# A change to a kernel

A Trainium2 kernel in Tile. Each change is traced through the code before it is run; then its result is given, and at the end why.

## The inputs

From the reference program:

~~~python
D_MODEL = 1024
BATCH = 1
SEQ = 256
DEPTH = 2
HEAD_DIM_ATTN = 64
N_HEADS_SB = 8
N_HEADS_DIL = 8
WIDTH_SB = N_HEADS_SB * HEAD_DIM_ATTN
WIDTH_DIL = N_HEADS_DIL * HEAD_DIM_ATTN
ATTN_WIDTH = WIDTH_SB + WIDTH_DIL
DIL_CONFIGS = ((128, 1), (512, 4), (2048, 16))
Q_BLOCK = 128
NUM_BUCKETS = 32
MAX_DISTANCE = 2048
N_HEADS_MLSTM = 8
HEAD_DIM_MLSTM = D_MODEL // N_HEADS_MLSTM
MLSTM_WIDTH = N_HEADS_MLSTM * HEAD_DIM_MLSTM
MLSTM_CHUNK = 128
CONV_WIDTH = 4
FORGET_BIAS_LO = 3.0
FORGET_BIAS_HI = 6.0
D_FF = 2816
N_EVEN = (DEPTH + 1) // 2
N_ODD = DEPTH // 2
EPS = 1e-6
N_EVEN_2 = (DEPTH + 1) // 2
N_ODD_2 = DEPTH // 2
HEAD_DIM = 64
NEG = -1e30
BIG = 1e30
NORM_EPS = 1e-6
N_BUCKETS = 32
MAX_DISTANCE_2 = 1024
N_BIAS_HEADS = 8
NSA_HEADS = 8
NSA_KV_HEADS = 2
NSA_GROUP = NSA_HEADS // NSA_KV_HEADS
CMP_LEN = 32
CMP_STRIDE = 16
CMP_HIDDEN = 256
SLC_BLOCK = 64
SLC_TOPN = 16
NSA_WINDOW = 512
NSA_QBLOCK = 128
MOBA_HEADS = 8
MOBA_BLOCK = 256
MOBA_TOPK = 3
MLA_HEADS = 4
def setup_inputs(seed=0):
    out = dict(first_inputs(seed))
    for name, value in second_inputs(seed + 1).items():
        if name != "x":
            out[name + "_2"] = value
    return out
def setup_inputs(seed=0):
    import zlib
    import numpy as np
    out = dict(_drawn_inputs(seed))
    spreads = {}
    factors = {'mlstm_head_g': 3.473,
     'rel_table_2': 3.129,
     'final_norm_2': 8.362,
     'norm_mix_2': 8.0,
     'norm_ffn_2': 3.498,
     'nsa_pos_k_2': 8.0,
     'nsa_pos_v_2': 8.0,
     'nsa_ck_w1_2': 4.53,
     'nsa_ck_w2_2': 5.074,
     'mla_q_norm_2': 8.0,
     'mla_kv_norm_2': 8.0,
     'mla_w_q_up_2': 3.111,
     'swa_sinks_2': 46.57}
    for name, (base, spread) in spreads.items():
        noise = np.random.default_rng([zlib.crc32(name.encode()), seed]).standard_normal(out[name].shape)
        drawn = base * np.exp(spread * noise) if base else spread * noise
        out[name] = jnp.asarray(drawn.astype(out[name].dtype))
    for name, factor in factors.items():
        out[name] = (out[name] * factor).astype(out[name].dtype)
    return out
~~~

## The kernel

This version passes the check below. Parts that the changes do not touch are left out, as marked.

~~~python
import math
from contextlib import ExitStack
import numpy as np
import concourse.bass as bass
import concourse.tile as tile
from concourse import mybir
import concourse._compat as _compat
def _warn_once_fixed(msg, *args, **kwargs):
    kwargs.pop("level", None)
_compat.warn_once_per_call_stack = _warn_once_fixed
# ... lines 11 to 16 stand in the diff
PSUM = bass.MemoryType.PSUM
T = 256
D = 1024
K = 8
FF = 2816
EPS = 1e-6
NEG = -1e30
def _bucket(dist, max_distance):
    d = np.maximum(dist, 1).astype(np.float32)
    lg = np.log((d / np.float32(16)).astype(np.float32)).astype(np.float32)
    lg = (lg / np.float32(math.log(max_distance / 16)) * np.float32(16)).astype(np.float32)
    return np.where(dist < 16, np.maximum(dist, 0), np.minimum(16 + lg.astype(np.int32), 31))
def _constants():
    c = {}
    i = np.arange(128)
    r, q = i[:, None], i[None, :]
    f = np.float32
# ... lines 34 to 40 stand in the diff
    c["c_sq"] = sq
    u = np.arange(384)
    delta = 255 - u
    oh = np.zeros((32, 2, 384), f)
    add = np.zeros((8, 2, 384), f)
    for j, md in enumerate((2048, 1024)):
        b = _bucket(np.maximum(delta, 0), md)
        oh[b, j, u] = 1.0
        oh[:, j, delta < 0] = 0.0
    cnt = ((delta <= 128).astype(int) + (delta % 4 == 0) + (delta % 16 == 0))
    with np.errstate(divide="ignore"):
        add[:, 0] = np.where((delta < 0) | (cnt == 0), NEG, np.log(np.maximum(cnt, 1)))
    add[:, 1] = np.where(delta < 0, NEG, 0.0)
    c["c_oh"] = oh
    c["c_add"] = add
    z = np.zeros((128, 256), f)
    z[np.arange(256)[None, :] > 128 + i[:, None]] = NEG
    c["c_causal"] = z
    rep = np.zeros((128, 128 + 8), f)
# ... lines 60 to 64 left out
    lc = np.zeros((128, 2, 2, 32), f)
    for j, win in enumerate((512, 128)):
        b = _bucket(np.arange(win), 1024)
        for o, q in enumerate((1, 0)):
            for p in range(128):
                n = np.bincount(b[q * 128 + p + 1:], minlength=32)
                with np.errstate(divide="ignore"):
                    lc[p, j, o] = np.where(n > 0, np.log(np.maximum(n, 1)), NEG)
    c["c_lc"] = lc
    inv = (10000.0 ** (-(np.arange(0, 64, 2, dtype=np.float32)) / np.float32(64))).astype(f)
    ang = (np.arange(T, dtype=f)[:, None] * inv[None, :]).astype(f).T
    rope = np.zeros((64, 2, T), f)
# ... lines 77 to 85 stand in the diff
    def __init__(self, ctx, tc, A):
        self.tc, self.nc, self.A, self.ctx = tc, tc.nc, A, ctx
        self.NR, self.NS = 5, 3
        self.const = ctx.enter_context(tc.tile_pool(name="const", bufs=1))
        self.raw = ctx.enter_context(tc.tile_pool(name="raw", bufs=self.NR))
        self.spl = ctx.enter_context(tc.tile_pool(name="spl", bufs=self.NS))
        self.wk = ctx.enter_context(tc.tile_pool(name="wk", bufs=1))
# ... lines 93 to 98 left out
        self.srt = None
# ... lines 100 to 104 left out
    def pump(self, defer=False):
        nc = self.nc
        if self.late:
            nc.vector.tensor_tensor(*self.late, OP.subtract)
            self.late = None
        while True:
            moved = False
            if self.n_load < len(self.queue) and self.n_load - self.n_split < self.NR:
                src, a, b = self.queue[self.n_load]
                t = self.raw.tile([128, a, b], FT, name="raw", tag="raw")
                nc.sync.dma_start(t, src)
                self.raws[self.n_load] = t
                self.n_load += 1
                moved = True
            if self.n_split < self.n_load and self.n_split - self.n_used < self.NS:
                src, a, b = self.queue[self.n_split]
                t = self.raws.pop(self.n_split)
                hi = self.spl.tile([128, a, b], FR, name="whi", tag="whi")
                lo = self.spl.tile([128, a, b], FR, name="wlo", tag="wlo")
                self.spls[self.n_split] = (hi, lo)
                self.n_split += 1
                moved = True
                if defer:
                    nc.scalar.activation(hi, t, AF.Copy)
                    self.late = lo, t, hi.bitcast(FT)
                    return
                self.split(hi, lo, t)
            if not moved:
                return
    def get(self, i=0, pump=True):
        if pump or self.late and self.n_split - 1 <= self.n_used + i:
            self.pump()
        return self.spls[self.n_used + i]
    def used(self, pump=True, defer=False):
        self.spls.pop(self.n_used)
        self.n_used += 1
        if pump:
            self.pump(defer)
    def split(self, hi, lo, x):
        self.nc.scalar.activation(hi, x, AF.Copy)
        self.nc.vector.tensor_tensor(lo, x, hi.bitcast(FT), OP.subtract)
    def mm3(self, out, w, wi, x, xi, start, stop):
        mm = self.nc.tensor.matmul
        (wh, wl), (xh, xl) = w, x
        mm(out, wh[wi], xh[xi], start=start, stop=False, skip_group_check=True)
        mm(out, wh[wi], xl[xi], start=False, stop=False, skip_group_check=True)
        mm(out, wl[wi], xh[xi], start=False, stop=stop, skip_group_check=True)
    def mm3s(self, todo, k):
        mm = self.nc.tensor.matmul
        for low in range(2):
            for out, (wh, wl), wi, (xh, xl), first in todo:
                if low:
                    mm(out, wh[:, k, wi], xl[:, k, :], start=False, stop=(k == K - 1), skip_group_check=True)
                else:
                    mm(out, wh[:, k, wi], xh[:, k, :], start=(first and k == 0), stop=False, skip_group_check=True)
                    mm(out, wl[:, k, wi], xh[:, k, :], start=False, stop=False, skip_group_check=True)
    def mm(self, out, w, x, start=True, stop=True):
        self.nc.tensor.matmul(out, w, x, start=start, stop=stop, skip_group_check=True)
    def bank(self, name="pw"):
        return self.psum.tile([128, 512], FT, name=name, tag="w", bufs=4)
# ... lines 165 to 168 left out
    def small(self, name, shape, src):
        t = self.const.tile(shape, FT, name=name)
        self.nc.gpsimd.dma_start(t, src)
        return t
    def bcast_rows(self, src, dims):
        return bass.AP(tensor=src.tensor, offset=src.offset, ap=[[0, 128]] + dims)
    def setup(self):
        nc, A, c = self.nc, self.A, self.const
# ... lines 177 to 181 left out
        ones = c.tile([128, 128], FT, name="ones")
        nc.gpsimd.memset(ones, 1.0)
        self.ones = ones
# ... lines 185 to 188 left out
        ident = c.tile([128, 128], FT, name="ident")
        nc.gpsimd.affine_select(out=ident, in_=ones, pattern=[[1, 128]], compare_op=OP.is_equal, fill=0.0, base=0,
                                channel_multiplier=-1)
        self.ident = ident
        self.x = self.wk.tile([128, K, T], FT, name="x", tag="x")
        nc.scalar.preload_act_table_set("silu_and_others")
        self.free_b = False
        return xin
    def setup_gains(self):
        nc, c = self.nc, self.const
        p = self.bank("pgain")
        nc.tensor.transpose(p[:, 0:96], self.grow, self.ident[0:96, 0:96])
# ... lines 201 to 204 left out
    def setup_late(self):
        nc, A, c = self.nc, self.A, self.const
        rows = {}
        for i, names in enumerate((("ada_b_2", "norm_mix_2", "norm_ffn_2"),
# ... lines 209 to 212 left out
            for name in names:
                v = A[name]
                m = int(np.prod(v.shape)) // 128
                nc.gpsimd.dma_start(t[n:n + m, :], bass.AP(tensor=v.tensor, offset=v.offset, ap=[[128, m], [1, 128]]))
                rows[name] = (i, n, m)
                n += m
            rows[i] = (t, n)
        csq = c.tile([128, 4, 128], FT, name="csq")
        nc.gpsimd.dma_start(csq, A["c_sq"][:, 0:4, :])
# ... lines 222 to 228 stand in the diff
        self.cw2 = c.tile([128, 2, 2, 64], FT, name="cw2")
        for i, n2 in enumerate(("nsa_ck_w2_2", "nsa_cv_w2_2")):
            nc.gpsimd.dma_start(self.cw2[:, i], A[n2][0].rearrange("(k p) d -> p k d", p=128))
# ... lines 232 to 238 stand in the diff
        for i in range(2):
            t, n = rows[i]
            p = self.bank("pprow")
            nc.tensor.transpose(p[:, 0:n], t[0:n, :], self.ident[0:n, 0:n])
# ... lines 243 to 246 left out
        self.cr = c.tile([128, 3, 128], FR, name="csr")
        nc.gpsimd.tensor_copy(self.cr[:, 0, :], self.ident)
# ... lines 249 to 253 left out
        self.gfin = cols("final_norm_2")
        self.cw = cols("mlstm_conv_w").rearrange("p (j m) -> p j m", j=4)
        self.hg = cols("mlstm_head_g")
        self.gq, self.gkv = cols("mla_q_norm_2"), cols("mla_kv_norm_2")
# ... lines 258 to 265 stand in the diff
        gain = self.nxt[0] == "gain"
        if gain:
            self.xh = self.wk.tile([128, K, T], FR, name="xnh")
            self.xl = self.wk.tile([128, K, T], FR, name="xnl")
            self.xn = (self.xh, self.xl)
        def copy(q):
            p = self.abank(q)
            for b in range(2):
                for k in range(2):
                    kk = 2 * q + k
                    nc.tensor.transpose(p[:, k * 256 + b * 128: k * 256 + b * 128 + 128],
                                        xin[:, b, kk * 128:(kk + 1) * 128], self.ident)
# ... lines 278 to 280 left out
            if gain:
                for k in range(2):
                    g = self.g[:, self.nxt[1], 2 * q + k:2 * q + k + 1]
                    nc.scalar.activation(self.xh[:, 2 * q + k, :], p[:, k * 256:(k + 1) * 256], AF.Copy, scale=g)
# ... lines 285 to 295 left out
        self.pump(True)
        for q in (2, 3):
            copy(q)
        self.pump(True)
        self.warm(9)
        for q in (2, 3):
            self.pre_low(q)
        self.pump()
        for q in range(4):
            self.square(self.x[:, 2 * q:2 * q + 2, :], q == 0, q == 3, nc.vector)
    def prepare(self):
        nc, A = self.nc, self.A
        self.strips = {}
        for j, table in ((0, A["rel_bias"]), (1, A["rel_table_2"])):
# ... lines 310 to 329 left out
            for q in range(4):
                p = self.bank("pstrip")
                self.mm(p, self.flip, f[:, 2 * q:2 * q + 2, :])
                nc.scalar.activation(s[:, 2 * q:2 * q + 2, :], p.rearrange("p (h j) -> p h j", h=2), AF.Copy)
            for i in ((0,), (1, 2))[j]:
                if i == 2:
                    nc.gpsimd.affine_select(out=s, in_=s, pattern=[[0, 8], [1, 256]], compare_op=OP.is_gt, fill=NEG,
# ... lines 337 to 341 left out
        nc, A, ap = self.nc, self.A, self.ph
# ... lines 343 to 380 left out
    def rsqrt(self, u, shape):
# ... lines 382 to 385 left out
        stt, tt = nc.vector.scalar_tensor_tensor, nc.vector.tensor_tensor
# ... lines 387 to 390 left out
        stt(t, t, 25.244674682617188, a, op0=OP.add, op1=OP.mult)
        stt(t, t, -42.85636520385742, a, op0=OP.add, op1=OP.mult)
        stt(y, t, 49.0879020690918, y, op0=OP.add, op1=OP.mult)
        return y
    def square(self, src, first, last, eng=None):
        tt = (eng or self.nc.gpsimd).tensor_tensor
# ... lines 397 to 400 left out
        sq = self.wk.tile([128, 512], FT, name="sq", bufs=2)
# ... lines 402 to 406 left out
    def r_cols(self, ps, n=D, s=None):
        v = self.wk.tile([128, 2], FT, name="st_v", bufs=2)
        self.col_sums(ps, self.sums if s is None else s, col=self.ones[:, 0:1])
# ... lines 410 to 414 left out
    def col_sums(self, ps, s, first=True, last=True, col=None):
# ... lines 416 to 419 left out
    def eps_cols(self, ps, v=None):
# ... lines 421 to 425 left out
    def r_rows(self, ps, y, name="rB"):
# ... lines 427 to 429 left out
    def pre_pair(self, q):
# ... lines 431 to 453 left out
        sq = wk.tile([128, 512], FT, name="sq", bufs=2)
# ... lines 455 to 461 left out
    def pre_low(self, q, which=0):
# ... lines 463 to 467 left out
    def pre_sums(self, q):
# ... lines 469 to 471 left out
        sq = self.sqs.pop(q)
# ... lines 473 to 485 left out
    def pre_end(self):
# ... lines 487 to 493 left out
        self.rc = self.rsqrt(self.psr[:, 0:2], [128, 2])
# ... lines 495 to 497 left out
        _, l, j, _ = self.nxt
        shift = self.mod[:, l, 24 * j:24 * j + 8]
        xg = self.xg
        for q in range(4):
# ... lines 502 to 508 left out
            for k in (2 * q, 2 * q + 1):
                nc.vector.scalar_tensor_tensor(self.xl[:, k, :], xg[:, k, :], shift[:, k:k + 1],
                                               self.xh[:, k, :].bitcast(FT), op0=OP.add, op1=OP.subtract)
        self.xn = (self.xh, self.xl)
    def moe_prep(self, l):
        nc = self.nc
        self.srow = self.wk.tile([128, D], FT, name="srow", tag="t8a")
        self.srt = self.wk.tile([128, 16], FT, name="srt")
        shift = [self.mod[:, l, 24 + k:25 + k].to_broadcast([128, 128]) for k in range(K)]
        for q in range(2):
            p = self.bank("psrow")
            for k in range(4):
                self.mm(p[:, k * 128:(k + 1) * 128], shift[4 * q + k], self.ident, start=(k == 0))
            nc.scalar.activation(self.srow[:, q * 512:(q + 1) * 512], p, AF.Copy)
# ... lines 523 to 525 left out
        nc.vector.tensor_copy(self.srt, p[:, 0:16])
        nc.scalar.preload_act_table_set("sigmoid_and_others")
# ... lines 528 to 533 left out
    def post_scale(self):
        k, tile = self.post.pop(0)
        self.nc.scalar.activation(self.og[:, k, :], tile, AF.Copy, scale=self.post_g[:, k:k + 1])
    def post_add(self, i, k, tile, scale=True):
        nc, wk = self.nc, self.wk
        if i % 2 == 0:
            self.sqp = wk.tile([128, 512], FT, name="sq", bufs=2) if i else self.ss
# ... lines 541 to 544 left out
        if scale and i < 7 and len(self.post) > 1:
            self.post_scale()
        self.sums = [t[:, o:o + T] for t in (self.ss, self.sqp) for o in (0, T)]
    def post_norm(self, ev=None):
# ... lines 549 to 551 left out
        self.pump(True)
        ps = self.bank("prs")
        self.eps_cols(ps, ev)
        self.col_sums(ps, self.sums, False)
        self.warm(6)
        r = self.p_rows(self.bank("prs"), self.rsqrt(ps[:, 0:2], [128, 2]))
        self.free_b = False
        tt = nc.vector.tensor_tensor
        def mult(q):
            s = slice(2 * q, 2 * q + 2)
            tt(og[:, s, :], og[:, s, :], r[:, None, :].to_broadcast([128, 2, T]), OP.mult)
        for k in range(2):
            tt(og[:, k, :], og[:, k, :], r, OP.mult)
            tt(self.x[:, k, :], og[:, k, :], self.x[:, k, :], OP.add)
        for q in range(4):
# ... lines 567 to 572 left out
            if q < 3:
                s = slice(2 * q + 2, 2 * q + 4)
                tt(self.x[:, s, :], og[:, s, :], self.x[:, s, :], OP.add)
            if q:
                self.pre_sums(q - 1)
# ... lines 578 to 587 stand in the diff
        self.free_b = True
        for k in (2 * q, 2 * q + 1):
            nc.vector.scalar_tensor_tensor(self.x[:, k, :], tiles[k], gate[:, k:k + 1], self.x[:, k, :],
                                           op0=OP.mult, op1=OP.add)
        self.pre_pair(q)
# ... lines 593 to 609 left out
    def ffn(self, l, j):
        with self.tc.tile_pool(name="ff", bufs=1) as fp:
# ... lines 612 to 614 left out
    def _ffn(self, l, j, fp):
# ... lines 616 to 619 left out
        h, ps = {}, {}
        st = {}
        def gate_up(f, which):
            w = self.get()
            p = self.bank(("pg", "pu")[which])
            for m in range(2):
                for k in range(K):
                    self.mm3(p[:, m * 256:(m + 1) * 256], w, (slice(None), k, slice(m * 128, (m + 1) * 128)),
                             xn, (slice(None), k, slice(None)), start=(m == 0 and k == 0), stop=(k == K - 1))
# ... lines 629 to 631 left out
            ps[f, which] = p
# ... lines 633 to 635 left out
        def evac(f):
            g, u = ps.pop((f, 0)), ps.pop((f, 1))
            sg = fp.tile([128, 512], FT, name="sg", bufs=2)
            nc.vector.tensor_tensor(sg.rearrange("p (m t) -> p m t", m=2), g.rearrange("p (m t) -> p m t", m=2),
                                    st["r"][:, None, :].to_broadcast([128, 2, T]), OP.mult)
            nc.scalar.activation(sg, sg, AF.Silu)
            nc.vector.tensor_tensor(sg, sg, u, OP.mult)
            hi = fp.tile([128, 512], FR, name="hh", bufs=2)
            lo = fp.tile([128, 512], FR, name="hl", bufs=2)
            self.split(hi, lo, sg)
            h[f] = (hi, lo)
        def down(f):
            w = self.get()
            hh = h.pop(f)
# ... lines 650 to 655 left out
            for i, (kk, m) in enumerate(order):
                self.mm3(acc[m // 2][:, (m % 2) * 256:(m % 2) * 256 + 256],
                         w, (slice(None), kk, slice(m * 128, (m + 1) * 128)),
# ... lines 659 to 719 left out
        for _ in range(2):
# ... lines 721 to 765 left out
    def fill_out(self, acc, x, r, c, pump=True, order=range(4)):
# ... lines 767 to 777 left out
    def run(self, *gens):
        for g in gens:
            for _ in g:
                pass
# ... lines 782 to 804 left out
    def pv(self, o, h, v, w, first=True):
# ... lines 806 to 853 left out
    def attn0(self):
        nc, wk, tc = self.nc, self.wk, self.tc
        with tc.tile_pool(name="at0", bufs=1) as ap:
# ... lines 857 to 861 left out
            def done(g, j):
                def f(p):
# ... lines 864 to 868 left out
                    else:
                        V[g] = ap.tile([128, 2, 256], FT, name="v", bufs=3)
                        for b in range(2):
                            nc.scalar.activation(V[g][:, b, :], p[:, b * 256:(b + 1) * 256], AF.Copy,
                                                 scale=st["c"][:, b:b + 1])
# ... lines 874 to 877 left out
            first = self.proj_first(xn)
# ... lines 879 to 902 left out
            def sel(h):
# ... lines 904 to 997 left out
    def mlstm(self):
        nc, wk, tc, A = self.nc, self.wk, self.tc, self.A
        with tc.tile_pool(name="ml0", bufs=1) as ap:
# ... lines 1001 to 1003 left out
            turn = iter([1, 0, 2, 3])
            more = self.alt(0, 1)
            def bank():
                i = next(turn, None)
                return more() if i is None else self.abank(i, "pf")
# ... lines 1009 to 1014 left out
            first = self.proj_first(xn)
            rc = self.r_cols(self.abank(2))
# ... lines 1017 to 1134 left out
            scale = 1.0 / math.sqrt(128)
            def s0(h):
                q, k = Q[h // 2][:, 0, h % 2, :], Q[h // 2][:, 1, h % 2, :]
                e = self.bank("pe")
                sel = self.ident[0:8, h:h + 1].to_broadcast([8, 128])
# ... lines 1140 to 1166 left out
            def s2(h):
# ... lines 1168 to 1183 left out
                if a:
                    hs = ap.tile([128, 2, T], FT, name="ml_h", bufs=2)
                    sq = ap.tile([128, 512], FT, name="ml_sq")
# ... lines 1187 to 1191 left out
            def s3(h):
# ... lines 1193 to 1195 left out
                hs, sq = st[j, "h"]
# ... lines 1197 to 1207 left out
            def s4(h):
# ... lines 1209 to 1212 left out
                hs, _ = st.pop((j, "h"))
# ... lines 1214 to 1265 left out
    def ada_finish(self):
        nc = self.nc
        if self.ada_n < 48:
            self.ada_end = 48
            with self.tc.tile_pool(name="adaf", bufs=1) as ap:
# ... lines 1271 to 1292 left out
    def ev(self):
        nc, wk, tc, A = self.nc, self.wk, self.tc, self.A
        with tc.tile_pool(name="ev", bufs=1) as ap:
# ... lines 1296 to 1307 left out
            def done_q(c):
                def f(p):
                    nc.scalar.activation(qk[:, 2 * c:2 * c + 2, :], p.rearrange("p (a t) -> p a t", a=2), AF.Copy,
                                         scale=0.125)
# ... lines 1312 to 1321 left out
            def done_b(g, j):
                def f(p):
                    if j == 0:
                        Q[g] = ap.tile([128, 4, T], FT, name="qkb", bufs=2)
                    if j < 2:
                        nc.scalar.activation(Q[g][:, 2 * j:2 * j + 2, :], p.rearrange("p (a t) -> p a t", a=2), AF.Copy,
                                             scale=(0.125, 1.0)[j])
# ... lines 1329 to 1505 left out
    def low_norm(self, src, nt, g, n, ap, name):
        nc, wk = self.nc, self.wk
        sq = ap.tile([128, nt, T], FT, name=name + "sq")
# ... lines 1509 to 1512 left out
        rc = self.r_cols(self.bank("prs"), n, s=[sq[:, 0, :]])
# ... lines 1514 to 1522 left out
    def od(self):
        nc, wk, tc, A = self.nc, self.wk, self.tc, self.A
        with tc.tile_pool(name="od", bufs=1) as ap:
# ... lines 1526 to 1552 left out
            def done_q(c):
                def f(p):
                    nc.scalar.activation(qk[:, 8 + 2 * c:10 + 2 * c, :], p.rearrange("p (a t) -> p a t", a=2), AF.Copy,
                                         scale=0.125)
# ... lines 1557 to 1569 left out
            def up_q():
                w = self.get()
                qn = self.low["qn"]
                for hp in range(2):
# ... lines 1574 to 1579 left out
                    nc.scalar.activation(qk[:, 2 * hp:2 * hp + 2, :], p.rearrange("p (a t) -> p a t", a=2), AF.Copy,
                                         scale=s192)
# ... lines 1582 to 1593 left out
            def up_kv():
# ... lines 1595 to 1599 left out
                for hp in range(2):
                    p = bank()
                    for a in range(2):
                        h = 2 * hp + a
                        self.mm3(p[:, a * 256:(a + 1) * 256], w, (slice(None), 0, slice(h * 256, h * 256 + 128)),
                                 kvn, (slice(None), 0, slice(None)), start=(a == 0), stop=True)
                    nc.scalar.activation(qk[:, 4 + 2 * hp:6 + 2 * hp, :], p.rearrange("p (a t) -> p a t", a=2), AF.Copy)
                    yield
                for b in range(2):
                    p = bank()
                    wv = [x[:, 0, :].rearrange("p (h c) -> p h c", c=256)[:, :, 128:256] for x in w]
                    self.mm3(p, kvn, (slice(None), 0, slice(b * 128, (b + 1) * 128)), wv,
                             (slice(None), slice(None), slice(None)), start=True, stop=True)
# ... lines 1613 to 1616 left out
            mix = [wk.tile([128, 2, 4, T], FR, name="mixA", tag="t8a")]
# ... lines 1618 to 1639 left out
            def s2(i):
# ... lines 1641 to 1649 left out
                else:
                    h = i - 8
                    if h == 0:
                        mix.append(wk.tile([128, 2, 4, T], FR, name="mixB", tag="xnh"))
# ... lines 1654 to 1658 left out
            self.run(fill)
            self.out_rest(acc, mix, mod=1)
    def plan_moe(self, l):
        A = self.A
# ... lines 1663 to 1671 left out
                self.plan(w[:, 2:4], 2, 1024)
    def route(self, ap, also, onehot):
        nc, A = self.nc, self.A
        AX = mybir.AxisListType.X
# ... lines 1676 to 1741 stand in the diff
            if self.srt is None:
                self.moe_prep(l)
# ... lines 1744 to 1767 stand in the diff
            bank = [self.bank() for _ in range(4)]
            def place(e, banks=(1, 1, 2, 3)):
                P = PP[e]
                x = ap.tile([128, K, 512], FR, name="xe", bufs=2)
                for a in range(2):
                    X[e + a] = [x[:, :, i * 256 + a * 128:i * 256 + (a + 1) * 128] for i in range(2)]
                for k in range(K):
                    p = bank[banks[k % 4]]
                    for o, src in ((0, hh), (256, hl)):
                        for b in range(2):
                            self.mm(p[:, o:o + 256], src[:, b, k * 128:(k + 1) * 128],
# ... lines 1779 to 1788 stand in the diff
                PT[e] = ap.tile([128, T], FR, name="PT", bufs=4)
                nc.vector.tensor_scalar(PT[e], p[:, 0:256], io[:, 128:129], None, op0=OP.is_equal)
                WS[e] = ap.tile([128, 1], FT, name="wslot", bufs=4)
                nc.vector.tensor_copy(WS[e], p[:, 256:257])
            def gate_up(e, i):
                for c in range(2):
                    w = self.get(0, False)
                    for k in range(4):
                        self.mm3(bank[i], X[e], (slice(None), 4 * c + k, slice(None)), w, (slice(None), k, slice(None)),
# ... lines 1798 to 1803 stand in the diff
                            self.pump()
# ... lines 1805 to 1812 stand in the diff
                lo = ap.tile([128, 512], FR, name="hel", bufs=2)
                self.split(hi, lo, p)
                H[e] = (hi, lo)
            def down(e):
# ... lines 1817 to 1828 stand in the diff
                    self.used(True, True)
                y = wk.tile([128, 2, D], FR, name="y", tag=("t8a", "t8b")[e % 2])
                yh, yl = y[:, 0], y[:, 1]
                for n in range(2):
                    s = slice(n * 512, (n + 1) * 512)
                    nc.scalar.activation(yh[:, s], ps[n], AF.Copy, scale=WS[e])
                    nc.vector.scalar_tensor_tensor(yl[:, s], ps[n], WS[e], yh[:, s].bitcast(FT), op0=OP.mult,
                                                   op1=OP.subtract)
                Y[e] = (yh, yl)
            def back(e):
                for k in range(K):
                    o = acc[k // 2][:, (k % 2) * 256:(k % 2) * 256 + 256]
                    for i in range(2):
# ... lines 1842 to 1865 stand in the diff
    def overflow(self, l, ap, hh, hl, W, rk, rkT, mxi, acc):
        nc, wk, tc, io, A = self.nc, self.wk, self.tc, self.iota, self.A
        most = nc.values_load(mxi[0:1, 0:1], min_val=0, max_val=T)
        with tc.If(most > 128):
            for e in range(16):
                P = ap.tile([128, 2, 128], FT, name="P2", tag="P", bufs=3)
                nc.vector.scalar_tensor_tensor(P, io[:, None, 0:128].to_broadcast([128, 2, 128]), 128.0,
                                               rk[:, :, e:e + 1].to_broadcast([128, 2, 128]),
                                               op0=OP.add, op1=OP.is_equal)
# ... lines 1875 to 1877 left out
                for k in range(K):
                    p = self.bank("p2")
                    for i, src in enumerate((hh, hl)):
                        for b in range(2):
                            self.mm(p[:, 0:128], src[:, b, k * 128:(k + 1) * 128].bitcast(FT), P[:, b, :],
# ... lines 1883 to 1893 left out
                s = ap.tile([128, 512], FT, name="s2", tag="sge", bufs=2)
# ... lines 1895 to 1897 left out
                for f in range(4):
                    nc.tensor.transpose(p[:, f * 128:(f + 1) * 128], s[:, f * 128:(f + 1) * 128], self.ident)
# ... lines 1900 to 1902 left out
                self.mm(p[:, 0:256], self.ident_r[0:16, e:e + 1].to_broadcast([16, 128]), rkT)
                for b in range(2):
                    self.mm(p[:, 256:257], P[:, b, :], W[:, b, e:e + 1], start=False, stop=(b == 1))
                pt = ap.tile([128, T], FT, name="pt2", tag="hel", bufs=2)
                nc.vector.tensor_scalar(pt, p[:, 0:256], -128.0, io[:, 128:129], op0=OP.add, op1=OP.is_equal)
                ws = ap.tile([128, 1], FT, name="ws2", tag="wslot", bufs=4)
                nc.vector.tensor_copy(ws, p[:, 256:257])
                ps = [self.bank("p2"), self.bank("p2")]
                w = s2[:, 2048:4096].rearrange("p (k c) -> p k c", k=2)
                for c in range(2):
                    nc.sync.dma_start(w, A["moe_w_down_2"][l, e].rearrange("(k p) c -> p k c", p=128)[:, 2 * c:2 * c + 2])
                    for f in range(2):
                        ff = 2 * c + f
                        for n in range(2):
                            self.mm(ps[n], hT[:, ff * 128:(ff + 1) * 128], w[:, f, n * 512:(n + 1) * 512],
                                    start=(ff == 0), stop=(ff == 3))
                y = wk.tile([128, D], FT, name="y2", tag="t8a")
                for n in range(2):
                    nc.scalar.activation(y[:, n * 512:(n + 1) * 512], ps[n], AF.Copy, scale=ws)
# ... lines 1922 to 1926 left out
    def final(self):
        self.store(self.xg, self.rc)
    def store(self, x, r=None):
        nc = self.nc
        i = 0
        for b in range(2):
            for q in range(2):
                p = self.bank("pout")
                for k in range(4):
                    nc.tensor.transpose(p[:, k * 128:(k + 1) * 128], x[:, 4 * q + k, b * 128:(b + 1) * 128], self.ident)
# ... lines 1937 to 1945 left out
def body(tc, A, out, stages=STAGES):
# ... lines 1947 to 1954 left out
    with ExitStack() as ctx:
        P = Prog(ctx, tc, A)
        P.out = out
# ... lines 1958 to 1966 left out
        P.nxt = need[stages[0]]
# ... lines 1968 to 1972 left out
        else:
            with tc.tile_pool(name="ff", bufs=1) as P.fp:
# ... lines 1975 to 1996 left out
_OUTS = [((1, T, D), "float32")]
def kernel(**inputs):
# ... lines 1999 to 2001 left out
    arrays, A = {}, {}
# ... lines 2003 to 2005 left out
        A[name] = nc.dram_tensor(f"in_{name}_dram", a.shape, mybir.dt.from_np(a.dtype), kind="ExternalInput").ap()
    for name, a in _constants().items():
        arrays[name] = a
        A[name] = nc.dram_tensor(name, a.shape, mybir.dt.from_np(a.dtype), kind="ExternalInput").ap()
    shape, dtype = _OUTS[0]
# ... lines 2011 to 2015 left out
~~~

## The check

Each version is built for the chip and then run in the instruction-level simulator with its race detector on. The run must end, and the outputs must be finite and agree with the reference within bounds. A version can fail by a data race, a semaphore race, a deadlock, NaN or inf, wrong values, a read of memory that it has not written, or a refusal by the build. The simulator fills memory that was never written with NaN and refuses most reads of bytes that still belong to an earlier tile. Tile gives a tile its slot at its first write; tiles of one tag take their slots in the order in which the code first writes them, while other ready work may be reordered; a deadlock over slots is found when the kernel is built. The race detector takes semaphore waits and drains, with what follows from them, as order. Queue order serves between TensorE's matmuls and transposes, except in the row-tile case below; on another engine it does not order a compute instruction's write after an earlier compute instruction's read, whatever the distance. It also counts as data races, when nothing orders them, two engines on one PSUM bank and 32-partition quadrant, reads included; two matmuls from different row tiles of one tiling mode into one bank and quadrant; and two Pool instructions in which different Q7 cores both read or both write the same 16 partitions, the cores being counted from each operand's start partition. A wait on an engine's compute instruction covers its earlier compute instructions. Most reads of SBUF or PSUM bytes last written under another tensor's name are refused, padding included.

## Change 1, to the kernel above

~~~diff
--- before.py
+++ after.py
@@ -11,6 +11,7 @@
 _compat.log.warn_once_per_call_stack = _warn_once_fixed
 FT = mybir.dt.float32
 FR = mybir.dt.float32r
+BF = mybir.dt.bfloat16
 I32 = mybir.dt.int32
 AF = mybir.ActivationFunctionType
 OP = mybir.AluOpType
@@ -34,7 +35,7 @@
     sq = np.zeros((128, 6, 128), f)
     sq[:, 0] = np.where(r >= q, -1.0, 0.0)
     sq[:, 1] = -1.0
-    sq[:, 2] = np.where(r < q, 1.0, 0.0)
+    sq[:, 2] = np.where(r < q, 1.0, 0.0) + 1024.0 * (r == q)
     sq[:, 3] = r + q == 127
     sq[:, 4] = np.where(r < q, 0.0, NEG)
     sq[:, 5] = np.where(r <= q, 0.0, NEG)
@@ -77,9 +78,10 @@
     rope[:, 0] = np.concatenate([np.cos(ang), np.cos(ang)])
     rope[:, 1] = np.concatenate([-np.sin(ang), np.sin(ang)])
     c["c_rope"] = rope
-    it = np.zeros((128, 129), f)
+    it = np.zeros((128, 145), f)
     it[:, :128] = np.arange(128)
     it[:, 128] = np.arange(128)
+    it[:, 129:] = -np.finfo(f).tiny * np.tri(4, k=-1).reshape(1, 16)
     c["c_iota"] = it
     return c
 class Prog:
@@ -222,7 +224,8 @@
         neg = self.wk.tile([128, 2, 128], FT, name="neg", tag="t8a")
         nc.gpsimd.dma_start(neg, A["c_sq"][:, 4:6, :])
         self.csq = csq
-        self.negtri, self.negone, self.tri, self.flip = (csq[:, i, :] for i in range(4))
+        self.negtri, self.negone, _, self.flip = (csq[:, i, :] for i in range(4))
+        self.count = c.tile([128, 2, 128], BF, name="count")
         self.wif = self.small("wif", [128, K, 16], A["mlstm_w_in"][0][:, 4096:4112].rearrange("(k p) c -> p k c", p=128))
         self.bg = self.small("bg", [8, 2], A["mlstm_b_gates"][0].rearrange("(j h) -> h j", j=2))
         self.wng = self.small("wng", [128, K, 24], A["ev_w_in_2"][0][:, 1280:1304].rearrange("(k p) c -> p k c", p=128))
@@ -232,7 +235,7 @@
         self.rep = self.small("rep", [128, 136], A["c_rep"])
         self.rw = self.small("rw", [128, K, 16], A["router_w_2"].rearrange("(k p) e -> p k e", p=128))
         self.rb = self.small("rb", [128, 16], self.bcast_rows(A["router_b_2"], [[1, 16]]))
-        self.iota = self.small("iota", [128, 129], A["c_iota"])
+        self.iota = self.small("iota", [128, 145], A["c_iota"])
         self.dram = self.ctx.enter_context(self.tc.tile_pool(name="dram", bufs=1, space=bass.MemoryType.DRAM))
         yield
         pcol = c.tile([128, 2, 128], FT, name="pcol")
@@ -258,8 +261,8 @@
         self.pos = pcol[:, 1, rows["nsa_pos_k_2"][1]:rows["nsa_pos_k_2"][1] + 32].rearrange("p (i j) -> p i j", i=2)
         self.ada_c = cols("c_2")
         nc.scalar.activation(self.ada_c, self.ada_c, AF.Silu)
-        self.dn = c.tile([128, 4], FT, name="dn")
-        nc.gpsimd.tensor_scalar(self.dn, self.iota[:, 0:4], -1.0, 4.0, op0=OP.mult, op1=OP.add)
+        nc.gpsimd.tensor_copy(self.count[:, 0, :], csq[:, 2, :])
+        nc.gpsimd.tensor_copy(self.count[:, 1, :], self.ones)
         yield
     def load_x(self, xin):
         nc = self.nc
@@ -578,10 +581,10 @@
         self.pre_sums(3)
         self.pre_end()
         self.pump()
-    def warm(self, n):
+    def warm(self, n, after=None):
         p = self.bank("pwarm")
-        for _ in range(n):
-            self.mm(p[:, 0:128], self.ident, self.ident)
+        for i in range(n):
+            self.mm(p[:, 0:128], self.ident, self.ident if i or after is None else after)
     def mod_pair(self, tiles, l, j, q):
         nc = self.nc
         gate = self.mod[:, l, 24 * j + 16:24 * j + 24]
@@ -1676,66 +1679,63 @@
         def new(name, shape):
             return ap.tile(shape, FT, name="rt_" + name)
         rb, p = self.rb, self.prt
+        tt, stt = nc.vector.tensor_tensor, nc.vector.scalar_tensor_tensor
         aff = new("aff", [128, 2, 16])
         for b in range(2):
-            nc.vector.scalar_tensor_tensor(aff[:, b, :], p[:, b * 16:b * 16 + 16], self.rc[:, b:b + 1], self.srt,
-                                           op0=OP.mult, op1=OP.add)
+            stt(aff[:, b, :], p[:, b * 16:b * 16 + 16], self.rc[:, b:b + 1], self.srt, op0=OP.mult, op1=OP.add)
         nc.scalar.activation(aff, aff, AF.Sigmoid)
-        next(also, None)
-        tt = nc.vector.tensor_tensor
-        bi = new("bi", [128, 8, 4])
+        next(also)
+        tie = self.iota[:, 129:145].rearrange("p (i j) -> p i j", i=4)
+        bi, gs = new("bi", [128, 8, 4]), new("gs", [128, 2, 4])
+        d, n = new("d", [128, 8, 4, 4]), new("n", [128, 8, 4])
+        dg, ng = new("dg", [128, 2, 4, 4]), new("ng", [128, 2, 4])
+        sel = new("sel", [128, 8, 4])
+        def larger(n, x, d, g):
+            tt(d, x[:, :, None, :].to_broadcast([128, g, 4, 4]), x[:, :, :, None].to_broadcast([128, g, 4, 4]),
+               OP.subtract)
+            next(also)
+            tt(d, d, tie[:, None].to_broadcast([128, g, 4, 4]), OP.is_gt)
+            nc.vector.tensor_reduce(n, d, axis=AX, op=OP.add)
         tt(bi.rearrange("p (b g) i -> p b (g i)", b=2), aff, rb[:, None, :].to_broadcast([128, 2, 16]), OP.add)
-        dn = self.dn
-        dnb = dn[:, None, :].to_broadcast([128, 8, 4])
-        def first(x, n, m, eq, v):
-            nc.vector.tensor_reduce(m, x, axis=AX, op=OP.max)
-            next(also, None)
-            tt(eq, x, m[:, :, None].to_broadcast([128, n, 4]), OP.is_equal)
-            tt(eq, eq, dn[:, None, :].to_broadcast([128, n, 4]), OP.mult)
-            nc.vector.tensor_reduce(v, eq, axis=AX, op=OP.max)
-            next(also, None)
-            tt(eq, eq, v[:, :, None].to_broadcast([128, n, 4]), OP.is_equal)
-        m1, m2, v1 = new("m1", [128, 8]), new("m2", [128, 8]), new("v1", [128, 8])
-        e1, e2, b2 = new("e1", [128, 8, 4]), new("e2", [128, 8, 4]), new("b2", [128, 8, 4])
-        first(bi, 8, m1, e1, v1)
-        nc.vector.scalar_tensor_tensor(b2, e1, NEG, bi, op0=OP.mult, op1=OP.add)
-        first(b2, 8, m2, e2, v1)
-        gs = new("gs", [128, 2, 4])
-        tt(gs.rearrange("p b g -> p (b g)"), m1, m2, OP.add)
-        gm, gv, ge = new("gm", [128, 2]), new("gv", [128, 2]), new("ge", [128, 2, 4])
-        first(gs, 2, gm, ge, gv)
-        M = new("M", [128, 2, 16])
-        Mv = M.rearrange("p b (g i) -> p (b g) i", g=4)
-        tt(Mv, e1, e2, OP.add)
-        tt(Mv, Mv, ge.rearrange("p b g -> p (b g)")[:, :, None].to_broadcast([128, 8, 4]), OP.mult)
+        larger(n, bi, d, 8)
+        self.warm(8, d[:, 0:8].rearrange("p g i j -> p (g i j)"))
+        stt(sel, n, 1.5, bi, op0=OP.is_lt, op1=OP.mult)
+        nc.vector.tensor_reduce(gs.rearrange("p b g -> p (b g)"), sel, axis=AX, op=OP.add)
+        nc.vector.tensor_scalar(sel, n, 1.5, None, op0=OP.is_lt)
+        larger(ng, gs, dg, 2)
+        M = ap.tile([128, 2, 16], BF, name="rt_M")
+        stt(M.rearrange("p b (g i) -> p (b g) i", g=4),
+            ng.rearrange("p b g -> p (b g)")[:, :, None].to_broadcast([128, 8, 4]), 0.5, sel, op0=OP.is_lt, op1=OP.mult)
+        p = self.bank("prk")
+        tri, ones = self.count[:, 0, :], self.count[:, 1, :]
+        self.mm(p[:, 0:32], tri, M.rearrange("p b e -> p (b e)"), stop=False)
+        self.mm(p[:, 16:32], ones, M[:, 0, :], start=False)
+        for b in range(2):
+            self.mm(p[:, 32:48], ones, M[:, b, :], start=False)
+        cnt = p[:, 0:32].rearrange("p (b e) -> p b e", b=2)
+        onehot(0, cnt)
+        rk = new("rk", [128, 2, 16])
+        nc.vector.tensor_scalar(rk, cnt, -1024.0, -1.0, op0=OP.add, op1=OP.max)
+        self.rk = rk
+        self.run(also)
         W = new("W", [128, 2, 16])
         tt(W, aff, M, OP.mult)
         ws = new("ws", [128, 2])
         nc.vector.tensor_reduce(ws, W, axis=AX, op=OP.add)
         nc.vector.reciprocal(ws, ws)
         tt(W, W, ws[:, :, None].to_broadcast([128, 2, 16]), OP.mult)
-        p = self.bank("prk")
-        self.mm(p[:, 0:16], self.tri, M[:, 0, :])
-        self.mm(p[:, 16:32], self.tri, M[:, 1, :], start=False, stop=False)
-        self.mm(p[:, 16:32], self.ones, M[:, 0, :], start=False)
-        self.mm(p[:, 32:48], self.ones, M[:, 0, :], start=False, stop=False)
-        self.mm(p[:, 32:48], self.ones, M[:, 1, :], start=False)
-        rk = new("rk", [128, 2, 16])
-        nc.vector.scalar_tensor_tensor(rk, p[:, 0:32].rearrange("p (b e) -> p b e", b=2), 1.0, M, op0=OP.add, op1=OP.mult)
-        nc.vector.tensor_scalar(rk, rk, -1.0, None, op0=OP.add)
-        self.rk = rk
-        onehot(0)
-        self.run(also)
         mx = new("mx", [128, 1])
         nc.vector.tensor_reduce(mx, p[:, 32:48], axis=AX, op=OP.max)
         mxi = ap.tile([128, 1], I32, name="rt_mxi")
         nc.vector.tensor_copy(mxi, mx)
-        p = self.bank("prkT")
-        for b in range(2):
-            nc.tensor.transpose(p[0:16, b * 128:(b + 1) * 128], rk[:, b, :], self.ident)
-        rkT = ap.tile([16, T], FR, name="rt_rkT")
-        nc.vector.tensor_copy(rkT, p[0:16, 0:256])
-        return W, rkT, mxi
+        def turned():
+            p = self.bank("prkT")
+            for b in range(2):
+                nc.tensor.transpose(p[0:16, b * 128:(b + 1) * 128], rk[:, b, :], self.ident)
+            rkT = ap.tile([16, T], FR, name="rt_rkT")
+            nc.vector.tensor_copy(rkT, p[0:16, 0:256])
+            return rkT
+        return W, turned, mxi
     def moe(self, l):
         nc, wk, tc = self.nc, self.wk, self.tc
         with tc.tile_pool(name="moe", bufs=1) as ap:
@@ -1744,24 +1744,43 @@
             hh = wk.tile([128, 2, D], FR, name="hh2", tag="xnh")
             hl = wk.tile([128, 2, D], FR, name="hl2", tag="xnl")
             def tokens():
-                for i in range(4):
-                    q, b = divmod(i, 2)
-                    s = slice(q * 512, (q + 1) * 512)
-                    t = ap.tile([128, 512], FT, name="htok", tag="sge", bufs=2)
-                    nc.vector.scalar_tensor_tensor(t, self.pxt[i], self.rc[:, b:b + 1], self.srow[:, s],
+                t = [ap.tile([128, 512], FT, name="htok", tag=g, bufs=2) for g in ("sge", "sge", "hel", "hel")]
+                part = [(divmod(i, 2)[1], slice(i // 2 * 512, i // 2 * 512 + 512)) for i in range(4)]
+                def high(i):
+                    b, s = part[i]
+                    nc.scalar.activation(hh[:, b, s], t[i], AF.Copy)
+                for i in (2, 3):
+                    b, s = part[i]
+                    nc.scalar.activation(t[i], self.pxt[i], AF.Copy, scale=self.rc[:, b:b + 1])
+                    nc.gpsimd.tensor_tensor(t[i], t[i], self.srow[:, s], OP.add)
+                for i in (0, 1):
+                    b, s = part[i]
+                    nc.vector.scalar_tensor_tensor(t[i], self.pxt[i], self.rc[:, b:b + 1], self.srow[:, s],
                                                    op0=OP.mult, op1=OP.add)
-                    nc.scalar.activation(hh[:, b, s], t, AF.Copy)
+                    high(i)
+                    nc.gpsimd.tensor_tensor(hl[:, b, s], t[i], hh[:, b, s].bitcast(FT), OP.subtract)
                     yield
-                    nc.vector.tensor_tensor(hl[:, b, s], t, hh[:, b, s].bitcast(FT), OP.subtract)
-                    yield
+                nc.scalar.preload_act_table_set("silu_and_others")
+                self.pump(True)
+                for i in (2, 3):
+                    high(i)
+                yield
+                for i in (2, 3):
+                    b, s = part[i]
+                    nc.vector.tensor_tensor(hl[:, b, s], t[i], hh[:, b, s].bitcast(FT), OP.subtract)
             also = tokens()
             io = self.iota
             X, PT, WS, H, Y, PP = {}, {}, {}, {}, {}, {}
-            def onehot(e):
-                PP[e] = ap.tile([128, 2, 2, 128], FR, name="P", bufs=3)
-                nc.vector.tensor_tensor(PP[e], io[:, None, None, 0:128].to_broadcast([128, 2, 2, 128]),
-                                        self.rk[:, :, e:e + 2, None].to_broadcast([128, 2, 2, 128]), OP.is_equal)
-            W, rkT, mxi = self.route(ap, also, onehot)
+            def onehot(e, cnt=None):
+                shape = [128, 2, 2, 128]
+                PP[e] = ap.tile(shape, FR, name="P", bufs=3)
+                slot = io[:, None, None, 0:128].to_broadcast(shape)
+                at = (self.rk if cnt is None else cnt)[:, :, e:e + 2, None].to_broadcast(shape)
+                if cnt is None:
+                    nc.vector.tensor_tensor(PP[e], slot, at, OP.is_equal)
+                else:
+                    nc.vector.scalar_tensor_tensor(PP[e], at, -1024.0, slot, op0=OP.add, op1=OP.is_equal)
+            W, turned, mxi = self.route(ap, also, onehot)
             rk = self.rk
             self.srt = None
             acc = self.acc()
@@ -1779,10 +1798,9 @@
                                     P[:, b].rearrange("p e s -> p (e s)"), start=(o == 0 and b == 0), stop=(b == 1))
                     nc.scalar.activation(x[:, k, :], p, AF.Copy)
                     yield
-            def slots(e):
+            def slots(e, p=bank[0]):
                 a = e % 2
                 P = PP[e - a]
-                p = bank[0]
                 self.mm(p[:, 0:256], self.ident_r[0:16, e:e + 1].to_broadcast([16, 128]), rkT)
                 for b in range(2):
                     self.mm(p[:, 256:257], P[:, b, a, :].bitcast(FT), W[:, b, e:e + 1], start=False, stop=(b == 1))
@@ -1798,6 +1816,8 @@
                                  start=(c == 0 and k == 0), stop=(c == 1 and k == 3))
                         if k == 1:
                             next(more, None)
+                            if e == 1 and i == 0:
+                                (slots, turn)[c](0, bank[2 + c])
                             if i == 1 and c == 0:
                                 H[e] = ap.tile([128, 512], FT, name="sge", bufs=2)
                                 nc.scalar.activation(H[e], bank[0], AF.Silu)
@@ -1805,8 +1825,7 @@
                     if i == 1 and c == 1:
                         nc.vector.tensor_tensor(H[e], H[e], bank[1], OP.mult)
                     self.used(True, True)
-            def turn(e):
-                p = bank[1]
+            def turn(e, p=bank[1]):
                 for f in range(4):
                     nc.tensor.transpose(p[:, f * 128:(f + 1) * 128], H[e][:, f * 128:(f + 1) * 128], self.ident)
                 hi = ap.tile([128, 512], FR, name="heh", bufs=2)
@@ -1817,12 +1836,12 @@
                 ps = bank[2:4]
                 for c in range(2):
                     w = self.get(0, False)
-                    for f in range(2):
-                        for n in range(2):
-                            ff = 2 * c + f
-                            self.mm3(ps[n], H[e], (slice(None), slice(ff * 128, (ff + 1) * 128)),
-                                     w, (slice(None), f, slice(n * 512, (n + 1) * 512)), start=(ff == 0), stop=(ff == 3))
-                        if f == 0:
+                    for i in range(4):
+                        f, n = divmod(i, 2)[::1 - 2 * c]
+                        ff = 2 * c + f
+                        self.mm3(ps[n], H[e], (slice(None), slice(ff * 128, (ff + 1) * 128)),
+                                 w, (slice(None), f, slice(n * 512, (n + 1) * 512)), start=(ff == 0), stop=(ff == 3))
+                        if i == 1:
                             if e < 15:
                                 (slots, turn)[c](e + 1)
                             self.pump()
@@ -1842,24 +1861,24 @@
                         self.mm(o, Y[e][i][:, k * 128:(k + 1) * 128], PT[e],
                                 start=(e == 0 and k % 2 == 0 and i == 0), stop=(e == 15 and i == 1))
             self.run(place(0, (0, 1, 2, 3)))
+            rkT = turned()
             onehot(2)
             self.pump()
-            for e in range(18):
+            for e in range(17):
                 if e < 16:
                     if e % 2 == 0:
                         more = place(e + 2) if e + 2 < 16 else iter(())
                     gate_up(e, 0)
-                if e >= 2:
+                if 2 <= e < 16:
                     back(e - 2)
                 if e < 16:
                     gate_up(e, 1)
                     if e % 2 == 0 and e + 4 < 16:
                         onehot(e + 4)
-                if e == 0:
-                    slots(0)
-                    turn(0)
-                elif e <= 16:
+                if 0 < e <= 16:
                     down(e - 1)
+            for e in (14, 15):
+                back(e)
             self.pump()
             self.overflow(l, ap, hh, hl, W, rk, rkT, mxi, acc)
             self.mod_add(self.tiles(acc), l, 1)
~~~

### Trace

1. The diff in order:
   - `BF` is added. `sq[:, 2]` gains 1024 on its diagonal. `c_iota` grows from 129 to 145 columns to hold a tie table.
   - `self.tri` goes. `self.count` [128,2,128] BF comes into the const pool, and `self.dn` goes.
   - `warm` takes `after`, the moving operand of its first matmul.
   - `route`: pairwise comparison replaces the max rounds; `M` is BF; counts go into `prk`; `onehot(0, cnt)` reads PSUM; the transpose of `rk` becomes the closure `turned`, which calls `self.bank("prkT")`.
   - `moe`: `tokens` is rewritten with tags `sge` and `hel`; `slots` and `turn` take a bank; `down` is reordered; `rkT = turned()` moves to after `place(0, (0, 1, 2, 3))`; the loop has 17 trips.

2. Does the comparison choose the same two experts? `d[i,j] = x[j] - x[i]`, and `tie[i,j]` is -tiny for i > j and zero otherwise. An equal earlier j gives 0 > -tiny, which counts; an equal later j gives 0 > 0, which does not. So `n[i]` is the rank with the first index favoured, and `n < 1.5` takes two. Groups use `ng < 0.5`, which takes one. `tri(4, k=-1)` reshaped to (1,16) fills columns 129 to 144. The values are right.

3. Counts. Diagonal 1024, 1 and 0 are exact in bf16, and M is 0 or 1. The first matmul on `p[:, 0:32]` has start, which clears the bank's written bits. `p[:, 16:32]` then accumulates block 0. `p[:, 32:48]` has start=False on clear bits, so b=0 overwrites and b=1 adds, as the Trainium skill states for PSUM accumulation. A chosen token reads 1024 + rank and an unchosen one at most 255, so `max(cnt - 1024, -1)` gives the rank or -1. `onehot(0, cnt)` compares cnt - 1024 with 0..127, and unchosen tokens are negative. It has one PSUM input, which is allowed. Its `at` needs steps 16, 1 and 0, three free dims on `scalar_tensor_tensor`. The Trainium skill names three 3-D patterns for the plain tensor-tensor form and does not say the limit for this one, so this stays a minor doubt.

4. Does `next(also)` without a default run out? `tokens` yields at i=0, i=1 and after the high parts of 2 and 3, three in all. `route` calls it after the sigmoid and once in each of two `larger` calls, three in all. `self.run(also)` finishes the two subtractions. It does not run out.

5. `tokens` buffers. `t[2]`, `t[3]` take two `hel` slots and `t[0]`, `t[1]` two `sge` slots, each written before it is read. The GpSimd ops touch only SBUF; ScalarE and VectorE read `pxt`. All four `pxt` reads precede `warm(8, ...)`, since i=1 falls in the second `next`. `self.pump(True)` may leave `late` set; the next `pump` writes that `lo` first, and `get(0, False)` also flushes it when needed. This closes.

6. `warm` with `after`: `d[:, 0:8]` flattens to 128 fp32 columns, written by the preceding `tt` calls and not rewritten afterwards. Its bank is `tag="w"`, read by nobody, and is released after the last matmul.

7. PSUM slots of tag `w`. The line is `return self.psum.tile([128, 512], FT, name=name, tag="w", bufs=4)`, so four slots exist. In `route`, `pwarm` and `prk` take slots and die: `prk` is last read by the `tensor_reduce` of `p[:, 32:48]`. Before the change `prkT` was also taken there, ahead of the four persistent banks.
   After the change `moe` runs `bank = [self.bank() for _ in range(4)]`, four tiles of tag `w`. `self.run(place(0, (0, 1, 2, 3)))` follows: k=0 writes bank[0], k=1 bank[1], k=2 bank[2], k=3 bank[3], and k=4 to 7 write them again. After it all four slots belong to bank[0] to bank[3].
   Next comes `rkT = turned()`, where `p = self.bank("prkT")` is a fifth tile of tag `w`, first written by the transposes after those four.

8. Can one of the four be released before `prkT` is written? A tile's release depends on all its accessors. bank[0] and bank[1] are written in `gate_up(0, 0)` and `gate_up(0, 1)` and on every later trip up to e=15. bank[2] is written by `slots(0, bank[2 + c])` at e=1, c=0; bank[3] by `turn(0, bank[3])` at c=1; both are the `ps` of `down` to the end. So none is free until the expert loop has issued its last uses.

9. Do those last uses need `prkT`? `slots` runs `self.mm(p[:, 0:256], self.ident_r[0:16, e:e + 1].to_broadcast([16, 128]), rkT)`. `rkT` is written by `nc.vector.tensor_copy(rkT, p[0:16, 0:256])`, which reads `prkT`. For e=0 the target is bank[2]; for later e it is the default bank[0], from `down`.
   - bank[2] waits for slots(0), and so for `rkT` and `prkT`.
   - bank[0] waits for slots(1) to slots(15), likewise.
   - bank[3] waits for the last `down`, which takes H from `turn`. Y uses `WS[e]`, read out of `slots`, and `down(1)` rewrites the bank after that evacuation of `down(0)`, so it waits too.
   - bank[1] serves the second `gate_up` and `turn` of every e. Weight slots are freed by `used` in queue order, and `down` comes in between, on one TensorE queue behind slots(0).
   Each release therefore follows a write of `rkT`, while that write needs one of these slots. The cycle closes.

10. Could reordering free it? `prkT` cannot move ahead of the four: tiles of one tag are first written in code order, and `place(0, ...)` stands before `turned()`. The older occupants `pwarm` and `prk` have already given their slots to the four.

11. The rest. `down` with `divmod(i, 2)[::1 - 2 * c]` gives (f, n) for c=0 and the swapped pair for c=1; all four pairs occur. Start with ff == 0 falls on the first write of each bank in c=0. The 17-trip loop plus `for e in (14, 15): back(e)` covers back(0) to back(15). No fault lies there.

12. Weighing. The values, `tokens` and the counting matmuls hold. The three-dim `scalar_tensor_tensor` is a possible refusal without a supporting line. The fifth `w` tile against four live ones is met on every schedule, so the forecast is a slot deadlock, found while building.

Verdict before the run: it deadlocks (chance of passing: 7 in 100).

### Result

The version was refused by the build.

~~~text
AssertionError: scalar_tensor_tensor: in0 lowers to [[512, 128], [16, 2], [1, 2], [0, 128]], which has 3 free dimensions of more than one element; the compiler back end takes at most two besides the partition dimension (contiguous dimensions merge: slice or rearrange the operand so that they do, or issue one scalar_tensor_tensor per outer index) (the compiler back end: "ScalarTensorTensor instruction requires 2D or 3D inputs")
  line 2005, in body: P.moe(int(s[3]))
  line 1783, in moe: W, turned, mxi = self.route(ap, also, onehot)
  line 1716, in route: onehot(0, cnt)
  line 1782, in onehot: nc.vector.scalar_tensor_tensor(PP[e], at, -1024.0, slot, op0=OP.add, op1=OP.is_equal)
~~~

## Trying a fix

Step 3's minor doubt is the refusal: 16, 1 and 0 are `at`'s steps over b, expert and slot, and 512 is the partition step. One instruction per `b` leaves two free dimensions. Steps 7 to 9 find a hidden slot deadlock; `turned` borrows `bank[2]`, idle then.

~~~diff
--- before.py
+++ after.py
@@ -1729,6 +1729,5 @@
         mxi = ap.tile([128, 1], I32, name="rt_mxi")
         nc.vector.tensor_copy(mxi, mx)
-        def turned():
-            p = self.bank("prkT")
+        def turned(p):
             for b in range(2):
                 nc.tensor.transpose(p[0:16, b * 128:(b + 1) * 128], rk[:, b, :], self.ident)
@@ -1780,5 +1779,7 @@
                     nc.vector.tensor_tensor(PP[e], slot, at, OP.is_equal)
                 else:
-                    nc.vector.scalar_tensor_tensor(PP[e], at, -1024.0, slot, op0=OP.add, op1=OP.is_equal)
+                    for b in range(2):
+                        nc.vector.scalar_tensor_tensor(PP[e][:, b], at[:, b], -1024.0, slot[:, b], op0=OP.add,
+                                                       op1=OP.is_equal)
             W, turned, mxi = self.route(ap, also, onehot)
             rk = self.rk
@@ -1862,5 +1863,5 @@
                                 start=(e == 0 and k % 2 == 0 and i == 0), stop=(e == 15 and i == 1))
             self.run(place(0, (0, 1, 2, 3)))
-            rkT = turned()
+            rkT = turned(bank[2])
             onehot(2)
             self.pump()
~~~

Each `b` leaves steps 1 and 0 for the count, 0 and 1 for the slots, and a contiguous output. No fifth `w` tile remains: the transposes follow the last `place(0, ...)` evacuation of `bank[2]`, and `place(2)` waits for the copy to `rkT` and restarts the bank with start. What remains is risk from the rewritten `tokens` and the left-out lines, whose scheduling has not yet been tested. Chance of passing: 80 in 100.

The patched version passed the check.

The run confirms that one instruction per `b` builds and, in the simulator and not on a chip, gives right values. It does not prove the deadlock of steps 7 to 9: the per-`b` hunk was never built without the `bank[2]` hunk. The patch cures the fault for the check and keeps the early `onehot(0, cnt)`. It spends a second Vector instruction there, and `place(2)` waits for the copy out of `bank[2]` before writing that bank.

## Why change 1 failed

The rule that decides the case comes from the message: beside the partition, the builder lets `scalar_tensor_tensor` operands keep at most two free dimensions of more than one element that do not merge. Before the change, `onehot` compared the same shape with plain `tensor_tensor`, which built. Adding -1024.0 within the comparison brought the stricter call in. The refusal comes while `route` is traced, before any slot is assigned.

On a chip. The build refuses this version, so no program exists and nothing reaches a chip.

The trace in hindsight. Step 3 had the place and the steps but left them as "a minor doubt", and step 12 ranked it below the deadlock. The Trainium skill's line on three 3-D patterns concerns the layout `s3s3d3_tt`, which has no immediate. The neighbouring code hinted at one: the passing `onehot` used plain `tensor_tensor` on this shape, and `overflow` gives its `scalar_tensor_tensor` operands with two free dimensions, one expert at a time.

The deadlock of steps 7 to 9 was forecast but not seen. The first build stopped in `route`, before `turned` was called, and the patched version no longer takes a `prkT` tile, so neither run confirms or refutes it. Step 9 is wrong in one detail: `turn` does not use bank[1] for every e, since `turn(0, bank[3])` uses bank[3], as step 8 says. Step 12 did not weigh the order of failure: an operand is refused as its line is traced, while slots are assigned later.

To carry over. Wherever a kernel issues `scalar_tensor_tensor`, above all where it replaces `tensor_tensor`, write out each operand's free dims after slicing and broadcasting, drop those of one element, merge the contiguous ones, and count those left: the builder takes at most two besides the partition.
